# A change to a kernel

A Trainium2 kernel in Tile for eight cores. Each change is traced through the code before it is run; then its result is given, and at the end why.

## The inputs

From the reference program:

~~~python
D_MODEL = 1024
BATCH = 1
SEQ = 2048
DEPTH = 1
D_RNN = D_MODEL
RNN_BLOCKS = 16
RNN_BLOCK = D_RNN // RNN_BLOCKS
CONV_WIDTH = 4
LRU_C = 8.0
N_HEADS = 8
HEAD_DIM = D_MODEL // (2 * N_HEADS)
V_DIM = 2 * HEAD_DIM
D_QK = N_HEADS * 2 * HEAD_DIM
D_ATTN = N_HEADS * V_DIM
Q_BLOCK = 128
SPLIT_SIZES = (D_RNN, D_RNN, D_QK, D_QK, D_ATTN, D_ATTN, 2 * D_MODEL)
D_IN_TOTAL = sum(SPLIT_SIZES)
NORM_EPS = 1e-6
kernel_name = "hawk_diffattn_gated_parallel_block"
_first_inputs = setup_float32
_narrow_inputs = setup_float32
~~~

The reference program's inputs, by name, type and shape, before any split over the cores:

~~~text
x: bfloat16 [1, 2048, 1024]
pre_g: bfloat16 [1, 1024]
post_g: bfloat16 [1, 1024]
w_in: bfloat16 [1, 1024, 8192]
conv_w: bfloat16 [1, 4, 1024]
conv_b: bfloat16 [1, 1024]
lru_wa: bfloat16 [1, 16, 64, 64]
lru_ba: bfloat16 [1, 16, 64]
lru_wx: bfloat16 [1, 16, 64, 64]
lru_bx: bfloat16 [1, 16, 64]
lru_a: bfloat16 [1, 1024]
attn_lq1: bfloat16 [1, 64]
attn_lk1: bfloat16 [1, 64]
attn_lq2: bfloat16 [1, 64]
attn_lk2: bfloat16 [1, 64]
subln_g: bfloat16 [1, 128]
w_br_rnn: bfloat16 [1, 1024, 1024]
w_br_attn: bfloat16 [1, 1024, 1024]
w_out: bfloat16 [1, 1024, 1024]
~~~

## The kernel

This version passes the check below.

~~~python
import concourse.bass as bass
import concourse.tile as tile
from concourse import mybir
from concourse.kernels.custom_comms.mesh import tile_mesh_alltoall_device
from concourse.replica_groups import get_cc_xor_peer_info
ALL = ("core_a", "core_b", "hbm")
F32 = mybir.dt.float32
BF = mybir.dt.bfloat16
ACT = mybir.ActivationFunctionType
ALU = mybir.AluOpType
AX = mybir.AxisListType
GROUPS = [list(range(8))]
EPS = 1e-6
LAM_INIT = 0.2
BOUND = 64.0
THR = (BOUND * 8.0) ** 2
def input_shard_spec():
    return {
        "conv_w": (None, None, ALL),
        "conv_b": (None, ALL),
        "lru_wa": (None, ALL, None, None),
        "lru_wx": (None, ALL, None, None),
        "lru_ba": (None, ALL, None),
        "lru_bx": (None, ALL, None),
        "lru_a": (None, ALL),
    }
def kernel(tc, ins, outs):
    nc = tc.nc
    out = outs[0]
    pid = nc.sync.partition_id()
    V, S, G, T = nc.vector, nc.scalar, nc.gpsimd, nc.tensor
    from contextlib import ExitStack
    with ExitStack() as st:
        cst = st.enter_context(tc.tile_pool(name="cst", bufs=1))
        big = st.enter_context(tc.tile_pool(name="big", bufs=1))
        ov = st.enter_context(tc.tile_pool(name="ov", bufs=1))
        wk = st.enter_context(tc.tile_pool(name="wk", bufs=2))
        sm = st.enter_context(tc.tile_pool(name="sm", bufs=4))
        pp = st.enter_context(tc.tile_pool(name="pp", bufs=2, space=bass.MemoryType.PSUM))
        ps_s = st.enter_context(tc.tile_pool(name="pss", bufs=4, space=bass.MemoryType.PSUM))
        ps_o = st.enter_context(tc.tile_pool(name="pso", bufs=2, space=bass.MemoryType.PSUM))
        ET = mybir.EngineType
        man = ExitStack()
        man.enter_context(tc.manual_schedule(engines={ET.PE, ET.SP, ET.Pool}))
        PIECES = ((0, 0, 2), (0, 2, 4), (0, 4, 8), (1, 0, 4), (1, 4, 8))
        ugs = [ov.tile([128, 8, t1 - t0, 128], BF, name=f"ug{p}{t0}", offset=p * 16384 + t0 * 2048) for p, t0, t1 in PIECES]
        def ug(p, t):
            for (pp_, t0, t1), tile_ in zip(PIECES, ugs):
                if pp_ == p and t0 <= t < t1:
                    return tile_[:, :, t - t0, :]
        wgm = ov.tile([128, 8, 2048], BF, name="wgm", offset=32768)
        wA = ov.tile([128, 8, 6, 128], BF, name="wA", offset=81920)
        xo = big.tile([128, 2, 1024], BF, name="xo")
        for p in range(2):
            nc.sync.dma_start(out=xo[:, p, :], in_=ins["x"][0, bass.ds(pid * 128 + p * 1024, 128), :])
        wv = ins["w_in"].rearrange("o (t p) f -> p (o t) f", p=128)
        def load_wA(part):
            return nc.sync.dma_start(out=wA[:, :, part, :], in_=wv[:, :, bass.ds(pid * 128 + part * 1024, 128)])
        def load_wgm(c):
            c0, c1 = c
            return nc.sync.dma_start(out=wgm[:, :, c0:c1], in_=wv[:, :, 6144 + c0:6144 + c1])
        load_wgm((0, 256))
        load_wA(2)
        load_wA(3)
        wg = cst.tile([128, 2, 128], BF, name="wg")
        V.memset(wg[0:64, :, 64:128], 0.0)
        V.memset(wg[64:128, :, 0:64], 0.0)
        for i, n in enumerate(("lru_wa", "lru_wx")):
            for g in range(2):
                nc.sync.dma_start(out=wg[g * 64:(g + 1) * 64, i, g * 64:(g + 1) * 64], in_=ins[n][0, g])
        lam_in = cst.tile([128, 4, 64], BF, name="lam_in")
        for i, n in enumerate(("attn_lq1", "attn_lk1", "attn_lq2", "attn_lk2")):
            nc.sync.dma_start(out=lam_in[:, i, :], in_=ins[n][0, :].partition_broadcast(128))
        prg = cst.tile([8, 128], BF, name="prg")
        S.dma_start(out=prg[:], in_=ins["pre_g"][0].rearrange("(t p) -> t p", p=128))
        prm = cst.tile([17, 128], BF, name="prm")
        S.dma_start(out=prm[0:4, :], in_=ins["conv_w"][0])
        S.dma_start(out=prm[4:5, :], in_=ins["conv_b"][:, :])
        S.dma_start(out=prm[5:6, :], in_=ins["lru_ba"][0].rearrange("g j -> (g j)").unsqueeze(0))
        ident = cst.tile([128, 128], BF, name="ident")
        G.memset(ident[:], 1.0)
        G.affine_select(out=ident[:], in_=ident[:], pattern=[[-1, 128]], compare_op=ALU.is_equal, fill=0.0, base=0, channel_multiplier=1)
        mhalf = cst.tile([128, 8], F32, name="mhalf")
        G.memset(mhalf[:], -0.5)
        for r0, src in ((6, ins["lru_bx"][0].rearrange("g j -> (g j)").unsqueeze(0)), (7, ins["lru_a"][:, :]),
                        (8, ins["subln_g"][:, :]), (9, ins["post_g"][0].rearrange("(t p) -> t p", p=128))):
            G.dma_start(out=prm[r0:r0 + src.shape[0], :], in_=src)
        def rsqrt(dst, src, n):
            G.tensor_tensor(dst, src, mhalf[:, 0:n], ALU.pow)
        qz = big.tile([128, 2, 2048], BF, name="qz")
        kz = big.tile([128, 2, 2048], BF, name="kz")
        lo, hi = slice(0, 64), slice(64, 128)
        V.memset(kz[hi, 0, :], 0.0)
        V.memset(kz[lo, 1, :], 0.0)
        uo = big.tile([128, 2, 8, 128], BF, name="uo")
        gcol = cst.tile([128, 8], F32, name="gcol")
        ppr = pp.tile([128, 8], BF, tag="p", name="ppr")
        T.transpose(ppr[:], prg[:], ident[0:8, 0:8])
        V.tensor_copy(gcol[:], ppr[:])
        uns = []
        for p in range(2):
            ss = sm.tile([128, 2], F32, tag="ss", name="ss")
            sq = wk.tile([128, 512], BF, tag="xc", name="sq", bufs=1)
            S.activation(sq[:], xo[:, p, 0:512], ACT.Square, accum_out=ss[:, 0:1])
            sq2 = wk.tile([128, 512], BF, tag="th", name="sq2", bufs=1)
            V.scalar_tensor_tensor(sq2[:], xo[:, p, 512:1024], 1.0, xo[:, p, 512:1024], ALU.mult, ALU.mult, accum_out=ss[:, 1:2])
            ms = sm.tile([128, 1], F32, tag="ms", name="ms")
            V.tensor_scalar(ms[:], ss[:, 0:1], ss[:, 1:2], 1024.0 * EPS, ALU.add, ALU.add)
            rs = sm.tile([128, 1], F32, tag="rs", name="rs")
            rsqrt(rs[:], ms[:], 1)
            un = wk.tile([128, 1024], BF, tag="un", name="un")
            for h in range(2):
                V.tensor_scalar(un[:, h * 512:(h + 1) * 512], xo[:, p, h * 512:(h + 1) * 512], rs[:], 32.0, ALU.mult, ALU.mult)
            uns.append(un)
        with tc.collective(replica_groups=GROUPS, shared_outs=[t_[:] for t_ in ugs], sems=len(PIECES), stream="u") as cc:
            incs = []
            for k, (p, t0, t1) in enumerate(PIECES):
                pt = ps_s.tile([128, t1 - t0, 128], BF, tag="s", name="pt")
                for t in range(t0, t1):
                    T.transpose(pt[:, t - t0, :], uns[p][:, t * 128:(t + 1) * 128], ident[:])
                V.tensor_tensor(uo[:, p, t0:t1, :], pt[:], gcol[:, t0:t1].unsqueeze(2).to_broadcast([128, t1 - t0, 128]), ALU.mult)
                incs.append(cc.remote_dma_broadcast_einops(
                    ugs[k][:].rearrange("p r t k -> p r (t k)"), uo[:, p, t0:t1, :].rearrange("p t k -> p (t k)"),
                    remote_sem=cc.sems[k], repeat="R p f -> S p R f"))
            trig = cc.last_trigger.ins.name
            for k in range(len(PIECES)):
                cc.wait_inc(cc.sems[k], incs[k], acquire=[ugs[k][:]])
        late = []
        for f, arg in ((load_wA, 4), (load_wA, 5), (load_wA, 0), (load_wA, 1), (load_wgm, (256, 1024)), (load_wgm, (1024, 2048))):
            ld = f(arg)
            if not late:
                tc.add_manual_dep(ld.ins, trig, mybir.DependencyInfo(mybir.DependencyClass.Sync, mybir.DependencyReason.DATA), reason="loads after the sends")
            late.append(ld)
        xq = cst.tile([64, 2, 1024], BF, name="xq")
        uq = big.tile([128, 8, 2, 64], BF, name="uq")
        for q in range(2):
            nc.sync.dma_start(out=xq[:, q, :], in_=ins["x"][0, bass.ds(pid * 64 + 1024 + q * 512, 64), :])
            for h in range(2):
                nc.sync.dma_start(out=uq[:, h * 4:h * 4 + 4, q, :], in_=ugs[3 + h][:, bass.ds(pid // 2 + q * 4, 1), :, bass.ds(pid % 2 * 64, 64)].squeeze(1))
        post_b = cst.tile([128, 1024], BF, name="post_b")
        nc.sync.dma_start(out=post_b[:], in_=ins["post_g"][0, :].partition_broadcast(128))
        G.memset(qz[hi, 0, :], 0.0)
        G.memset(qz[lo, 1, :], 0.0)
        bones = cst.tile([128, 2], BF, name="bones")
        G.memset(bones[:], 0.0)
        G.memset(bones[0:64, 0:1], 1.0)
        G.memset(bones[64:128, 1:2], 1.0)
        onec = cst.tile([128, 1], BF, name="onec")
        G.memset(onec[:], 1.0)
        xr = big.tile([128, 3 + 2048], BF, name="xr")
        G.memset(xr[:, 0:3], 0.0)
        va = big.tile([128, 16, 129], BF, name="va")
        G.memset(va[:, :, 128:129], 1.0)
        for r in (64, 96):
            G.memset(kz[r:r + 1, 0, :], 1.0)
            G.memset(kz[r - 64:r - 63, 1, :], 1.0)
        prmf = cst.tile([128, 17], F32, name="prmf")
        ppr = pp.tile([128, 17], BF, tag="p", name="ppr")
        T.transpose(ppr[:], prm[:], ident[0:17, 0:17])
        V.tensor_copy(prmf[:], ppr[:])
        hb = cst.tile([128, 2], F32, name="hb")
        V.tensor_scalar(hb[:], prmf[:, 5:7], 0.5, None, ALU.mult)
        cwf = prmf[:, 0:4]
        ab = cst.tile([128, 4], F32, name="ab")
        S.activation(ab[:, 0:1], prmf[:, 7:8], ACT.Abs)
        S.activation(ab[:, 0:1], ab[:, 0:1], ACT.Exp, scale=-1.0)
        S.activation(ab[:, 0:1], ab[:, 0:1], ACT.Ln, bias=1.0)
        V.tensor_scalar(ab[:, 1:2], prmf[:, 7:8], -1.0, 0.0, ALU.mult, ALU.max)
        V.tensor_tensor(ab[:, 2:3], ab[:, 0:1], ab[:, 1:2], ALU.add)
        sp4 = cst.tile([128, 2], F32, name="sp4")
        V.tensor_scalar(sp4[:, 0:1], ab[:, 2:3], 4.0, None, ALU.mult)
        V.tensor_scalar(sp4[:, 1:2], ab[:, 2:3], -4.0, None, ALU.mult)
        subf = cst.tile([128, 1], F32, name="subf")
        V.tensor_scalar(subf[:], prmf[:, 8:9], (1.0 - LAM_INIT) * 0.5, None, ALU.mult)
        pg32 = cst.tile([128, 8], F32, name="pg32")
        V.tensor_scalar(pg32[:], prmf[:, 9:17], 32.0, None, ALU.mult)
        gt = big.tile([128, 2, 8, 256], BF, name="gt")
        W = {"later": lambda k, fn: fn()}
        def gm_unit(u):
            ps = pp.tile([128, 2, 256], F32, tag="p", name="ps")
            for j in range(2):
                col = (u * 2 + j) * 128
                for t in range(8):
                    T.matmul(ps[:, j, 0:128], wgm[:, t, col:col + 128], uo[:, 0, t, :], start=t == 0, stop=t == 7)
                for t in range(8):
                    T.matmul(ps[:, j, 128:256], wgm[:, t, col:col + 128], uq[:, t, :, :], start=t == 0, stop=t == 7)
                if j == 0:
                    yield
            tg = wk.tile([128, 2, 256], BF, tag="tg", name="tg", bufs=1)
            S.activation(tg[:], ps[:], ACT.Tanh, scale=0.5)
            d = (u % 4) * 2
            def evac():
                V.tensor_scalar(gt[:, u // 4, d:d + 2, :], tg[:], 0.5, 0.5, ALU.mult, ALU.add)
            W["later"](1, evac)
            yield
        def gm_half(u, p):
            ps = pp.tile([128, 2, 128], F32, tag="p", name="ps")
            for j in range(2):
                col = (u * 2 + j) * 128
                for t in range(8):
                    rhs = uo[:, 0, t, :] if p == 0 else uq[:, t, :, :]
                    T.matmul(ps[:, j, :], wgm[:, t, col:col + 128], rhs, start=t == 0, stop=t == 7)
            tg = wk.tile([128, 2, 128], BF, tag="tg", name="tg", bufs=1)
            S.activation(tg[:], ps[:], ACT.Tanh, scale=0.5)
            d = (u % 4) * 2
            def evac():
                V.tensor_scalar(gt[:, u // 4, d:d + 2, p * 128:p * 128 + 128], tg[:], 0.5, 0.5, ALU.mult, ALU.add)
            W["later"](1, evac)
        gm_half(0, 0)
        def mm(ps, part, c, ts):
            for t in ts:
                T.matmul(ps, wA[:, t, part, :], ug(c // 2, t)[:, (c % 2) * 4:(c % 2) * 4 + 4, :], start=t == 0, stop=t == 7)
        def qk_mm(tiles, p, t0, t1):
            for g in range(4):
                mm(tiles[g][:], 2 + g % 2, p * 2 + g // 2, range(t0, t1))
        def qk_evac(tiles, p):
            res = []
            for g in range(4):
                c, n = p * 2 + g // 2, g % 2
                tk = slice(c * 512, (c + 1) * 512)
                ps = tiles[g]
                sqn = wk.tile([128, 512], BF, tag="sqn", name="sqn", bufs=4)
                if n == 0:
                    V.tensor_copy(qz[lo, 0, tk], ps[lo, :])
                    V.tensor_copy(qz[hi, 1, tk], ps[hi, :])
                    V.tensor_tensor(sqn[lo, :], qz[lo, 0, tk], qz[lo, 0, tk], ALU.mult)
                    V.tensor_tensor(sqn[hi, :], qz[hi, 1, tk], qz[hi, 1, tk], ALU.mult)
                else:
                    S.copy(kz[lo, 0, tk], ps[lo, :])
                    S.copy(kz[hi, 1, tk], ps[hi, :])
                    S.activation(sqn[:], ps[:], ACT.Square)
                res.append((n, c, sqn))
            return res
        pnq = ps_o.tile([128, 16, 2, 2], F32, tag="o", name="pnq")
        def qk_norm(res):
            for n, c, sqn in res:
                for k in range(4):
                    T.matmul(pnq[:, c * 4 + k, n, :], sqn[:, k * 128:(k + 1) * 128], bones[:], start=True, stop=True)
        t0 = [ps_s.tile([128, 512], F32, tag="s", name="pqk") for _ in range(4)]
        qk_mm(t0, 0, 0, 2)
        qk_mm(t0, 0, 2, 4)
        qk_mm(t0, 0, 4, 8)
        r0 = qk_evac(t0, 0)
        t1 = [ps_s.tile([128, 512], F32, tag="s", name="pqk") for _ in range(4)]
        qk_mm(t1, 1, 0, 4)
        qk_norm(r0)
        qk_mm(t1, 1, 4, 8)
        r1 = qk_evac(t1, 1)
        sza = big.tile([128, 16, 128], BF, name="sza")
        def vza(u):
            ps = pp.tile([128, 2, 256], F32, tag="p", name="ps")
            for j in range(2):
                ti = u * 2 + j
                for t in range(8):
                    T.matmul(ps[:, j, :], ug(ti // 8, t)[:, ti % 8, :], wA[:, t, 4:6, :], start=t == 0, stop=t == 7)
            ti = u * 2
            tz = wk.tile([128, 2, 128], F32, tag="tz", name="tz")
            S.activation(tz[:], ps[:, :, 128:256], ACT.Tanh, scale=0.5)
            V.tensor_copy(va[:, ti:ti + 2, 0:128], ps[:, :, 0:128])
            V.scalar_tensor_tensor(sza[:, ti:ti + 2, :], tz[:], 1.0, ps[:, :, 128:256], ALU.add, ALU.mult)
        yrs = big.tile([128, 8, 2, 128], BF, name="yrs")
        a = ov.tile([128, 2048], F32, name="a", offset=65536)
        m2 = ov.tile([128, 2048], F32, name="m2", offset=73728)
        bb = ov.tile([128, 2048], F32, name="bb", offset=94208)
        lam_t = cst.tile([128, 64], F32, name="lam_t")
        lam_s = cst.tile([128, 4], F32, name="lam_s")
        for i in range(2):
            V.scalar_tensor_tensor(lam_t[:], lam_in[:, 2 * i, :], 1.0, lam_in[:, 2 * i + 1, :], ALU.mult, ALU.mult, accum_out=lam_s[:, i:i + 1])
        S.activation(lam_s[:, 0:2], lam_s[:, 0:2], ACT.Exp)
        V.tensor_tensor(lam_s[:, 2:3], lam_s[:, 0:1], lam_s[:, 1:2], ALU.subtract)
        lam = cst.tile([128, 1], F32, name="lam")
        V.tensor_scalar(lam[:], lam_s[:, 2:3], LAM_INIT, None, ALU.add)
        def xr_proj(c):
            ps = ps_s.tile([128, 512], F32, tag="s", name="ps")
            mm(ps[:], 0, c, range(8))
            S.copy(xr[:, 3 + c * 512:3 + (c + 1) * 512], ps[:])
            xc = wk.tile([128, 512], F32, tag="xc", name="xc", bufs=1)
            S.activation(xc[:], xr[:, c * 512:c * 512 + 512], ACT.Identity, bias=prmf[:, 4:5], scale=cwf[:, 0:1])
            for k in range(1, 3):
                V.scalar_tensor_tensor(xc[:], xr[:, c * 512 + k:c * 512 + k + 512], cwf[:, k:k + 1], xc[:], ALU.mult, ALU.add)
            xb = W[f"xb{c}"] = wk.tile([128, 512], BF, tag="xb", name="xb", bufs=3)
            V.scalar_tensor_tensor(xb[:], xr[:, c * 512 + 3:c * 512 + 515], cwf[:, 3:4], xc[:], ALU.mult, ALU.add)
        def lru(c):
            xb = W[f"xb{c}"]
            tk = slice(c * 512, (c + 1) * 512)
            pr = ps_s.tile([128, 512], F32, tag="s", name="pr")
            T.matmul(pr[:], wg[:, 0, :], xb[:], start=True, stop=True)
            tr = wk.tile([128, 512], F32, tag="tr", name="tr")
            S.activation(tr[:], pr[:], ACT.Tanh, bias=hb[:, 0:1], scale=0.5)
            pi = ps_s.tile([128, 512], F32, tag="s", name="pi")
            T.matmul(pi[:], wg[:, 1, :], xb[:], start=True, stop=True)
            ti_ = wk.tile([128, 512], BF, tag="ti", name="ti_")
            S.activation(ti_[:], pi[:], ACT.Tanh, bias=hb[:, 1:2], scale=0.5)
            S.activation(a[:, tk], tr[:], ACT.Exp, bias=sp4[:, 1:2], scale=sp4[:, 1:2])
            th = wk.tile([128, 512], F32, tag="th", name="th", bufs=1)
            S.activation(th[:], tr[:], ACT.Tanh, bias=sp4[:, 0:1], scale=sp4[:, 0:1])
            (V if c == 3 else G).tensor_tensor(tr[:], a[:, tk], a[:, tk], ALU.mult)
            V.scalar_tensor_tensor(m2[:, tk], tr[:], 1.0, th[:], ALU.add, ALU.mult)
            V.scalar_tensor_tensor(bb[:, tk], ti_[:], 1.0, xb[:], ALU.add, ALU.mult)
        for step in ("x0", "v0", "x1", "v1", "x2", "n", "l0", "v2", "x3", "v3", "l1", "o", "g1", "l2", "v4", "w", "l3", "v5", "v6", "g2", "v7"):
            if step[0] == "v":
                vza(int(step[1]))
            elif step[0] == "x":
                xr_proj(int(step[1]))
            elif step[0] == "l":
                lru(int(step[1]))
            elif step[0] == "g":
                for _ in gm_unit(int(step[1])):
                    pass
            elif step == "n":
                qk_norm(r1)
                nm1 = cst.tile([128, 4], BF, name="nm1")
                V.tensor_reduce(nm1[:].rearrange("p (n c) -> p n c", n=2), pnq[:].rearrange("p t n c -> p n c t"), AX.X, ALU.max)
            elif step == "o":
                pk = ps_o.tile([2, 2, 128], BF, tag="o", name="pk")
                for n in range(2):
                    T.transpose(pk[:, n, :], nm1[:, n * 2:n * 2 + 2], ident[:])
                nm2 = cst.tile([2, 4], F32, name="nm2")
                V.tensor_reduce(nm2[:, 0:2], pk[:], AX.X, ALU.max)
                V.tensor_tensor(nm2[:, 2:3], nm2[:, 0:1], nm2[:, 1:2], ALU.mult)
                okb = cst.tile([2, 1], BF, name="okb")
                V.tensor_scalar(okb[:], nm2[:, 2:3], THR, None, ALU.is_le)
            else:
                pk2 = ps_o.tile([1, 1], F32, tag="o", name="pk2")
                T.matmul(pk2[:], okb[:], bones[0:2, 0:1], start=True, stop=True)
                oki = cst.tile([1, 1], mybir.dt.int32, name="oki")
                V.tensor_copy(oki[:], pk2[:])
        S.activation(m2[:], m2[:], ACT.Sqrt)
        man.close()
        nok = nc.values_load(oki[0:1, 0:1], min_val=0, max_val=2)
        with tc.If(nok < 2, preferred_fallthrough_block=False):
            nmz = big.tile([128, 2, 128], BF, name="nmz")
            V.memset(nmz[:], 0.0)
            for i in range(16):
                qs = slice(i * 128, (i + 1) * 128)
                nk = (i + 1) * 128
                nch = (nk + 511) // 512
                mx = sm.tile([128, 2, 4], F32, tag="mx", name="mx")
                for c in range(2):
                    for ch in range(nch):
                        w = min(512, nk - ch * 512)
                        ps = pp.tile([128, 512], F32, tag="p", name="ps")
                        last = ch == nch - 1
                        T.matmul(ps[:, 0:w], qz[:, c, qs], kz[:, c, ch * 512:ch * 512 + w], start=True, stop=True)
                        if last:
                            dm = wk.tile([128, 128], F32, tag="dm", name="dm", bufs=1)
                            V.tensor_copy(dm[:], ps[:, w - 128:w])
                            G.affine_select(out=dm[:], in_=dm[:], pattern=[[-1, 128]], compare_op=ALU.is_ge, fill=-3e38, base=0, channel_multiplier=1)
                            V.reduce_max(mx[:, c, ch:ch + 1], dm[:], axis=AX.X)
                            if w > 128:
                                m1 = sm.tile([128, 1], F32, tag="m1", name="m1")
                                V.reduce_max(m1[:], ps[:, 0:w - 128], axis=AX.X)
                                V.tensor_tensor(mx[:, c, ch:ch + 1], mx[:, c, ch:ch + 1], m1[:], ALU.max)
                        else:
                            V.reduce_max(mx[:, c, ch:ch + 1], ps[:], axis=AX.X)
                nf = sm.tile([128, 2], F32, tag="nf", name="nf")
                V.tensor_reduce(nf[:], mx[:, :, 0:nch], AX.X, ALU.max, negate=True)
                for c in range(2):
                    r = 64 - 64 * c
                    V.tensor_copy(nmz[:, c, r:r + 1], nf[:, c:c + 1])
                    V.tensor_tensor(nmz[:, c, r + 32:r + 33], nf[:, c:c + 1], nmz[:, c, r:r + 1], ALU.subtract)
                    pm = ps_o.tile([128, 128], BF, tag="o", name="pm")
                    T.transpose(pm[:], nmz[:, c, :], ident[:])
                    for rr in (r, r + 32):
                        V.tensor_copy(qz[rr:rr + 1, c, qs], pm[rr:rr + 1, :])
        man2 = ExitStack()
        man2.enter_context(tc.manual_schedule(engines={ET.PE, ET.SP, ET.DVE}))
        pending = []
        def later(k, fn):
            if W.get("now"):
                fn()
            else:
                pending.append([k, fn])
        def tick():
            due = [p for p in pending if p[0] <= 1]
            pending[:] = [[k - 1, fn] for k, fn in pending if k > 1]
            for _, fn in due:
                fn()
        W["later"] = later
        def prod(c):
            tk = slice(c * 512, (c + 1) * 512)
            bm = G.tensor_tensor(bb[:, tk], bb[:, tk], m2[:, tk], ALU.mult)
            tc.add_manual_dep(bm.ins, W["mask"], mybir.DependencyInfo(mybir.DependencyClass.NoSync, mybir.DependencyReason.DATA), reason="behind the masks")
        def scan(c):
            tk = slice(c * 512, (c + 1) * 512)
            h = m2
            V.tensor_tensor_scan(h[:, tk], a[:, tk], bb[:, tk], 0.0 if c == 0 else h[:, c * 512 - 1:c * 512], ALU.mult, ALU.add)
        def exchange():
            W["yrv"] = ov.tile([128, 8, 2, 128], BF, name="yrv", offset=90112)
            tile_mesh_alltoall_device(
                tc, W["yrv"][:].rearrange("p r a k -> p r (a k)"), yrs[:].rearrange("p r a k -> p r (a k)"), replica_groups=GROUPS, stream="r")
            for n, o, src in (("wbr", 0, "w_br_rnn"), ("wba", 16384, "w_br_attn"), ("wo", 65536, "w_out")):
                W[n] = ov.tile([128, 8, 1024], BF, name=n, offset=o)
                nc.sync.dma_start(out=W[n][:], in_=ins[src].rearrange("o (t p) f -> p (o t) f", p=128))
        def zr_proj(c):
            tk = slice(c * 512, (c + 1) * 512)
            ps = pp.tile([128, 512], F32, tag="p", name="ps")
            mm(ps[:], 1, c, range(4))
            yield
            mm(ps[:], 1, c, range(4, 8))
            tz2 = wk.tile([128, 512], F32, tag="tz2", name="tz2", bufs=1)
            S.activation(tz2[:], ps[:], ACT.Tanh, scale=0.5)
            def evac():
                V.scalar_tensor_tensor(tz2[:], tz2[:], 1.0, ps[:], ALU.add, ALU.mult)
                ydst = yrs[:, c * 4:c * 4 + 4, 0, :] if c < 2 else yrs[:, :, 1, (c - 2) * 64:(c - 2) * 64 + 64]
                ns = 4 if c < 2 else 8
                V.scalar_tensor_tensor(
                    ydst, m2[:, tk].rearrange("p (s k) -> p s k", s=ns), 0.25,
                    tz2[:].rearrange("p (s k) -> p s k", s=ns), ALU.mult, ALU.mult)
                if c == 3:
                    exchange()
            later(1, evac)
            yield
        gmi = [None]
        def gms():
            for u in range(3, 8):
                yield from gm_unit(u)
        def rnn():
            g = gmi[0] = gms()
            gm_half(0, 1)
            yield
            for k in range(6):
                if k >= 2:
                    prod(k - 2)
                next(g)
                yield
            for c in range(4):
                scan(c)
                yield from zr_proj(c)
        def br_r(p, pl=pp, tg_="p"):
            if p == 0:
                W["trg"] = ov.tile([128, 8, 256], BF, name="trg", offset=81920)
            pk_ = slice(p * 128, (p + 1) * 128)
            for d4 in range(2):
                ps = pl.tile([128, 4, 128], F32, tag=tg_, name="ps")
                for j in range(4):
                    dt = d4 * 4 + j
                    for e in range(8):
                        T.matmul(ps[:, j, :], W["wbr"][:, e, dt * 128:(dt + 1) * 128], W["yrv"][:, e, p, :], start=e == 0, stop=e == 7)
                    if j == 1:
                        yield
                V.tensor_tensor(W["trg"][:, d4 * 4:d4 * 4 + 4, pk_], ps[:], gt[:, 0, d4 * 4:d4 * 4 + 4, pk_], ALU.mult)
                yield
        yas = [big.tile([128, 8, w], BF, name=f"yas{p}") for p, w in enumerate((128, 64, 64))]
        yav = [big.tile([128, 8, w], BF, name=f"yav{p}") for p, w in enumerate((128, 64, 64))]
        def send(p, ot, og, r0, nr):
            with tc.collective(replica_groups=GROUPS, shared_outs=[og[:]], sems=2, stream=f"o{p}") as cc:
                for arm in tc.SwitchCoreId([ET.Pool], n=256):
                    me = arm.logical % 8
                    to = get_cc_xor_peer_info(arm.logical, me, node_id_4=arm.node_id_4)
                    for n in range(2):
                        cs = slice(n * 512, (n + 1) * 512)
                        cc.remote_dma(og[:, me, cs], ot[:, cs], remote_sem=cc.sems[n], pid=to.peer_pid,
                                      routing_id=to.peer_routing_id, dma_engine_mask=to.peer_dma_mask)
                    if me == 0:
                        inc = sum(
                            bin(get_cc_xor_peer_info(arm.logical ^ r, r, node_id_4=arm.node_id_4).peer_dma_mask).count("1")
                            for r in range(8))
                        for n in range(2):
                            cc.wait_inc(cc.sems[n], inc, acquire=[og[:, :, n * 512:(n + 1) * 512]])
            with tc.If(pid == 0, preferred_fallthrough_block=True):
                for n in range(2):
                    cs = slice(n * 512, (n + 1) * 512)
                    nc.sync.dma_start(
                        out=out[0, r0:r0 + nr, cs].rearrange("(r k) f -> k r f", r=8), in_=og[:, :, cs]
                    )
        def tail0(p=0):
            pk_ = slice(p * 128, (p + 1) * 128)
            mT = ov.tile([128, 8, 128], BF, name=f"mT{p}", offset=86016 + p * 2048)
            for d4 in range(2):
                ps = pp.tile([128, 4, 128], F32, tag="p", name="ps")
                for j in range(4):
                    dt = d4 * 4 + j
                    for e in range(8):
                        T.matmul(ps[:, j, :], W["wba"][:, e, dt * 128:(dt + 1) * 128], yav[p][:, e, :], start=e == 0, stop=e == 7)
                    if j == 1:
                        yield
                tm = wk.tile([128, 4, 128], F32, tag="tz2", name="tm", bufs=1)
                V.tensor_tensor(tm[:], ps[:], gt[:, 1, d4 * 4:d4 * 4 + 4, pk_], ALU.mult)
                V.tensor_tensor(mT[:, d4 * 4:d4 * 4 + 4, :], tm[:], W["trg"][:, d4 * 4:d4 * 4 + 4, pk_], ALU.add)
                yield
            yy = ov.tile([128, 2, 512], F32, name="yy", offset=94208)
            s2 = sm.tile([128, 4], F32, tag="s2", name="s2")
            ysq = wk.tile([128, 512], BF, tag="xc", name="ysq", bufs=1)
            yf = yy[:].rearrange("p n f -> p (n f)")
            for n, (c0, w) in enumerate(((0, 512), (512, 512))):
                cs = slice(c0, c0 + w)
                ps = pp.tile([128, 512], F32, tag="p", name="ps")
                for dt in range(8):
                    T.matmul(ps[:, 0:w], mT[:, dt, :], W["wo"][:, dt, cs], start=dt == 0, stop=dt == 7)
                    if dt == 3:
                        yield
                S.activation(ysq[:, 0:w], ps[:, 0:w], ACT.Square, accum_out=s2[:, n:n + 1])
                def evac(cs=cs, ps=ps, w=w):
                    V.scalar_tensor_tensor(yf[:, cs], ps[:, 0:w], 32.0, post_b[:, cs], ALU.mult, ALU.mult)
                later(1, evac)
                yield
            ms = sm.tile([128, 1], F32, tag="ms", name="ms")
            V.tensor_scalar(ms[:], s2[:, 1:2], s2[:, 0:1], 1024.0 * EPS, ALU.add, ALU.add)
            rs = sm.tile([128, 1], F32, tag="rs", name="rs")
            rsqrt(rs[:], ms[:], 1)
            ot = wk.tile([128, 1024], BF, tag="un", name="ot")
            def fin():
                for n in range(2):
                    cs = slice(n * 512, (n + 1) * 512)
                    V.scalar_tensor_tensor(ot[:, cs], yy[:, n, :], rs[:], xo[:, p, cs], ALU.mult, ALU.add)
            later(2, fin)
            def out_():
                og = ov.tile([128, 8, 1024], BF, name="og0", offset=32768)
                send(0, ot, og, 0, 1024)
            later(4, out_)
            yield
        def tailT(p):
            k0 = 64 + p * 64
            pk_ = slice(k0, k0 + 64)
            mT = ov.tile([128, 8, 64], BF, name=f"mT{p}", offset=87040 + p * 1024)
            for d4 in range(2):
                ps = ps_s.tile([128, 4, 64], F32, tag="s", name="ps")
                for j in range(4):
                    dt = d4 * 4 + j
                    for e in range(8):
                        T.matmul(ps[:, j, :], W["wba"][:, e, dt * 128:(dt + 1) * 128], yav[p][:, e, :], start=e == 0, stop=e == 7)
                tm = wk.tile([128, 4, 64], F32, tag="tz2", name="tm", bufs=1)
                V.tensor_tensor(tm[:], ps[:], gt[:, 1, d4 * 4:d4 * 4 + 4, pk_], ALU.mult)
                V.tensor_tensor(mT[:, d4 * 4:d4 * 4 + 4, :], tm[:], W["trg"][:, d4 * 4:d4 * 4 + 4, pk_], ALU.add)
                yield
            banks = [ps_s.tile([128, 4, 64], F32, tag="s", name="ps") for _ in range(2)]
            for dh in range(2):
                for eh in range(2):
                    for j in range(4):
                        e0 = (eh * 4 + j) * 128
                        for dt in range(dh * 4, dh * 4 + 4):
                            T.matmul(banks[eh][:, j, :], W["wo"][:, dt, e0:e0 + 128], mT[:, dt, :],
                                     start=dt == 0 and j == 0, stop=dt == 7, skip_group_check=True)
                if dh == 0:
                    yield
            yts, sqs = [], []
            for eh in range(2):
                ps = banks[eh]
                sqT = wk.tile([128, 4, 64], BF, tag="sqT", name="sqT")
                S.activation(sqT[:], ps[:], ACT.Square)
                yT = wk.tile([128, 4, 64], BF, tag="yT", name="yT")
                V.tensor_tensor(yT[:], ps[:], pg32[:, eh * 4:eh * 4 + 4].unsqueeze(2).to_broadcast([128, 4, 64]), ALU.mult)
                yts.append(yT)
                sqs.append(sqT)
            yield
            py = pp.tile([64, 1024], BF, tag="p", name="py")
            pq = pp.tile([64, 1], F32, tag="p", name="pq")
            for eh in range(2):
                for j in range(4):
                    T.matmul(pq[:], sqs[eh][:, j, :], onec[:], start=eh == 0 and j == 0, stop=eh == 1 and j == 3)
                for j in range(4):
                    e0 = (eh * 4 + j) * 128
                    T.transpose(py[:, e0:e0 + 128], yts[eh][:, j, :], ident[:])
            ms = sm.tile([64, 1], F32, tag="ms", name="ms")
            V.tensor_scalar(ms[:], pq[:], 1.0, 1024.0 * EPS, ALU.mult, ALU.add)
            rs = sm.tile([64, 1], F32, tag="rs", name="rs")
            G.tensor_tensor(rs[:], ms[:], mhalf[0:64, 0:1], ALU.pow)
            yield
            ot = wk.tile([64, 1024], BF, tag="un", name="ot")
            xres = xq[:, p - 1, :]
            for n in range(2):
                cs = slice(n * 512, (n + 1) * 512)
                V.scalar_tensor_tensor(ot[:, cs], py[:, cs], rs[:], xres[:, cs], ALU.mult, ALU.add)
            og = ov.tile([64, 8, 1024], BF, name=f"og{p}", offset=49152 if p == 1 else 0)
            send(p, ot, og, 512 + p * 512, 512)
            yield
        batches = [(i, j0, min(2, i + 1 - j0)) for i in range(16) for j0 in range(0, i + 1, 2)]
        pts, pos = {}, {}
        def emit_S(b):
            i, j0, n = batches[b]
            qs = slice(i * 128, (i + 1) * 128)
            ps = ps_s.tile([128, 2, 2, 128], F32, tag="s", name="ps")
            for jj in range(n):
                j = j0 + jj
                for c in range(2):
                    T.matmul(ps[:, jj, c, :], kz[:, c, j * 128:(j + 1) * 128], qz[:, c, qs], start=True, stop=True)
            pt = wk.tile([128, 2, 2, 128], BF, tag="pt", name="pt", bufs=6)
            S.activation(pt[:, 0:n], ps[:, 0:n], ACT.Exp, scale=0.125)
            if j0 + n == i + 1:
                af = G.affine_select(out=pt[:, n - 1], in_=pt[:, n - 1], pattern=[[0, 2], [1, 128]], compare_op=ALU.is_ge, fill=0.0, base=0, channel_multiplier=-1)
                W["mask"] = af.ins.name
            pts[b] = pt
        def emit_AV(b):
            i, j0, n = batches[b]
            if j0 == 0:
                pos[i] = ps_o.tile([128, 2, 256], F32, tag="o", name="po")
            po, pt = pos[i], pts.pop(b)
            for jj in range(n):
                j = j0 + jj
                for c in range(2):
                    T.matmul(po[:, c, 0:129], pt[:, jj, c, :], va[:, j, :], start=j == 0 and c == 0, stop=j == i, skip_group_check=True)
            if j0 + n < i + 1:
                return None
            ri = sm.tile([128, 2], F32, tag="ri", name="ri")
            V.reciprocal(ri[:], po[:, :, 128])
            l2 = sm.tile([128, 1], F32, tag="l2", name="l2")
            V.tensor_tensor(l2[:], ri[:, 1:2], lam[:], ALU.mult)
            t2 = wk.tile([128, 128], F32, tag="t2", name="t2")
            V.tensor_scalar(t2[:], po[:, 1, 0:128], l2[:], None, ALU.mult)
            o = wk.tile([128, 128], F32, tag="o", name="o", bufs=4)
            V.scalar_tensor_tensor(o[:], po[:, 0, 0:128], ri[:, 0:1], t2[:], ALU.mult, ALU.subtract)
            ss = sm.tile([128, 1], F32, tag="ss", name="ss")
            V.scalar_tensor_tensor(t2[:], o[:], 1.0, o[:], ALU.mult, ALU.mult, accum_out=ss[:])
            ms = sm.tile([128, 1], F32, tag="ms", name="ms")
            V.tensor_scalar(ms[:], ss[:], 1.0 / 128, EPS, ALU.mult, ALU.add)
            rs = sm.tile([128, 1], F32, tag="rs", name="rs")
            rsqrt(rs[:], ms[:], 1)
            ya = wk.tile([128, 128], BF, tag="ya", name="ya", bufs=4)
            def gate():
                V.scalar_tensor_tensor(ya[:], o[:], rs[:], sza[:, i, :], ALU.mult, ALU.mult)
            later(2, gate)
            return ya
        def emit_T(i, ya):
            pm = pp.tile([128, 128], BF, tag="p", name="pm")
            T.transpose(pm[:], ya[:], ident[:])
            if i < 8:
                V.tensor_scalar(yas[0][:, i, :], pm[:], subf[:], None, ALU.mult)
            else:
                r2 = (i % 4) * 2
                V.tensor_scalar(yas[i // 4 - 1][:, r2:r2 + 2, :], pm[:].rearrange("p (s k) -> p s k", s=2), subf[:], None, ALU.mult)
            if i in (7, 11, 15):
                q = {7: 0, 11: 1, 15: 2}[i]
                tile_mesh_alltoall_device(tc, yav[q][:], yas[q][:], replica_groups=GROUPS, stream=f"a{q}")
        def chain():
            yield from rnn()
            yield from gmi[0]
            yield from br_r(0)
            yield from tail0()
        fill = chain()
        pend = []
        AHEAD = 3
        nb = len(batches)
        cost = [n + 1 + (2 if i < 4 else 0) for i, _, n in batches]
        used, done, total = 0, 0, 32
        span = sum(cost[:-4])
        for b in range(AHEAD):
            emit_S(b)
        for b in range(nb):
            if b + AHEAD < nb:
                emit_S(b + AHEAD)
            used += cost[b]
            while done < min(total, total * used // span):
                next(fill, None)
                done += 1
            ya = emit_AV(b)
            tick()
            pend = [(d - 1, i, y) for d, i, y in pend]
            while pend and pend[0][0] <= 0:
                emit_T(*pend.pop(0)[1:])
            if ya is not None:
                pend.append((5, batches[b][0], ya))
        for _ in fill:
            pass
        r1_, t1_, t2_ = br_r(1, ps_s, "s"), tailT(1), tailT(2)
        next(r1_)
        tick()
        next(r1_)
        tick()
        next(r1_)
        tick()
        for _, i, y in pend:
            emit_T(i, y)
        for g in (r1_, t1_, t1_, t1_, t2_, t1_, t2_, t1_, t2_, t1_, t2_, t2_, t2_):
            next(g)
            tick()
        man2.close()
~~~

## The check

Each version is built for the chip and then run in the instruction-level simulator with its race detector on. The run must end, and the outputs must be finite and agree with the reference within bounds. A version can fail by a data race, a semaphore race, a deadlock, NaN or inf, wrong values, a read of memory that it has not written, or a refusal by the build. The simulator fills memory that was never written with NaN and refuses most reads of bytes that still belong to an earlier tile. Tile gives a tile its slot at its first write; tiles of one tag take their slots in the order in which the code first writes them, while other ready work may be reordered; a deadlock over slots is found when the kernel is built.

## Change 1, to the kernel above

~~~diff
--- before.py
+++ after.py
@@ -87,11 +87,9 @@
             G.dma_start(out=prm[r0:r0 + src.shape[0], :], in_=src)
         def rsqrt(dst, src, n):
             G.tensor_tensor(dst, src, mhalf[:, 0:n], ALU.pow)
-        qz = big.tile([128, 2, 2048], BF, name="qz")
-        kz = big.tile([128, 2, 2048], BF, name="kz")
+        qz = big.tile([128, 2048], BF, name="qz")
+        kz = big.tile([128, 2048], BF, name="kz")
         lo, hi = slice(0, 64), slice(64, 128)
-        V.memset(kz[hi, 0, :], 0.0)
-        V.memset(kz[lo, 1, :], 0.0)
         uo = big.tile([128, 2, 8, 128], BF, name="uo")
         gcol = cst.tile([128, 8], F32, name="gcol")
         ppr = pp.tile([128, 8], BF, tag="p", name="ppr")
@@ -139,8 +137,8 @@
                 nc.sync.dma_start(out=uq[:, h * 4:h * 4 + 4, q, :], in_=ugs[3 + h][:, bass.ds(pid // 2 + q * 4, 1), :, bass.ds(pid % 2 * 64, 64)].squeeze(1))
         post_b = cst.tile([128, 1024], BF, name="post_b")
         nc.sync.dma_start(out=post_b[:], in_=ins["post_g"][0, :].partition_broadcast(128))
-        G.memset(qz[hi, 0, :], 0.0)
-        G.memset(qz[lo, 1, :], 0.0)
+        osl = big.tile([128, 16, 128], BF, name="osl")
+        G.memset(osl[:], 0.0)
         bones = cst.tile([128, 2], BF, name="bones")
         G.memset(bones[:], 0.0)
         G.memset(bones[0:64, 0:1], 1.0)
@@ -151,9 +149,6 @@
         G.memset(xr[:, 0:3], 0.0)
         va = big.tile([128, 16, 129], BF, name="va")
         G.memset(va[:, :, 128:129], 1.0)
-        for r in (64, 96):
-            G.memset(kz[r:r + 1, 0, :], 1.0)
-            G.memset(kz[r - 64:r - 63, 1, :], 1.0)
         prmf = cst.tile([128, 17], F32, name="prmf")
         ppr = pp.tile([128, 17], BF, tag="p", name="ppr")
         T.transpose(ppr[:], prm[:], ident[0:17, 0:17])
@@ -221,13 +216,10 @@
                 ps = tiles[g]
                 sqn = wk.tile([128, 512], BF, tag="sqn", name="sqn", bufs=4)
                 if n == 0:
-                    V.tensor_copy(qz[lo, 0, tk], ps[lo, :])
-                    V.tensor_copy(qz[hi, 1, tk], ps[hi, :])
-                    V.tensor_tensor(sqn[lo, :], qz[lo, 0, tk], qz[lo, 0, tk], ALU.mult)
-                    V.tensor_tensor(sqn[hi, :], qz[hi, 1, tk], qz[hi, 1, tk], ALU.mult)
+                    V.tensor_copy(qz[:, tk], ps[:])
+                    V.tensor_tensor(sqn[:], qz[:, tk], qz[:, tk], ALU.mult)
                 else:
-                    S.copy(kz[lo, 0, tk], ps[lo, :])
-                    S.copy(kz[hi, 1, tk], ps[hi, :])
+                    S.copy(kz[:, tk], ps[:])
                     S.activation(sqn[:], ps[:], ACT.Square)
                 res.append((n, c, sqn))
             return res
@@ -329,40 +321,54 @@
         man.close()
         nok = nc.values_load(oki[0:1, 0:1], min_val=0, max_val=2)
         with tc.If(nok < 2, preferred_fallthrough_block=False):
-            nmz = big.tile([128, 2, 128], BF, name="nmz")
-            V.memset(nmz[:], 0.0)
             for i in range(16):
                 qs = slice(i * 128, (i + 1) * 128)
                 nk = (i + 1) * 128
                 nch = (nk + 511) // 512
-                mx = sm.tile([128, 2, 4], F32, tag="mx", name="mx")
-                for c in range(2):
+                po = ps_o.tile([128, 2, 256], F32, tag="o", name="po")
+                for c, rows in enumerate((lo, hi)):
+                    mx = sm.tile([128, 4], F32, tag="mx", name="mx")
+                    pss = []
                     for ch in range(nch):
                         w = min(512, nk - ch * 512)
-                        ps = pp.tile([128, 512], F32, tag="p", name="ps")
-                        last = ch == nch - 1
-                        T.matmul(ps[:, 0:w], qz[:, c, qs], kz[:, c, ch * 512:ch * 512 + w], start=True, stop=True)
-                        if last:
+                        ps = ps_s.tile([128, 512], F32, tag="s", name="ps")
+                        pss.append((ps, w))
+                        T.matmul(ps[:, 0:w], qz[rows, qs], kz[rows, ch * 512:ch * 512 + w], start=True, stop=True)
+                        if ch == nch - 1:
                             dm = wk.tile([128, 128], F32, tag="dm", name="dm", bufs=1)
                             V.tensor_copy(dm[:], ps[:, w - 128:w])
                             G.affine_select(out=dm[:], in_=dm[:], pattern=[[-1, 128]], compare_op=ALU.is_ge, fill=-3e38, base=0, channel_multiplier=1)
-                            V.reduce_max(mx[:, c, ch:ch + 1], dm[:], axis=AX.X)
+                            V.reduce_max(mx[:, ch:ch + 1], dm[:], axis=AX.X)
                             if w > 128:
                                 m1 = sm.tile([128, 1], F32, tag="m1", name="m1")
                                 V.reduce_max(m1[:], ps[:, 0:w - 128], axis=AX.X)
-                                V.tensor_tensor(mx[:, c, ch:ch + 1], mx[:, c, ch:ch + 1], m1[:], ALU.max)
+                                V.tensor_tensor(mx[:, ch:ch + 1], mx[:, ch:ch + 1], m1[:], ALU.max)
                         else:
-                            V.reduce_max(mx[:, c, ch:ch + 1], ps[:], axis=AX.X)
-                nf = sm.tile([128, 2], F32, tag="nf", name="nf")
-                V.tensor_reduce(nf[:], mx[:, :, 0:nch], AX.X, ALU.max, negate=True)
-                for c in range(2):
-                    r = 64 - 64 * c
-                    V.tensor_copy(nmz[:, c, r:r + 1], nf[:, c:c + 1])
-                    V.tensor_tensor(nmz[:, c, r + 32:r + 33], nf[:, c:c + 1], nmz[:, c, r:r + 1], ALU.subtract)
-                    pm = ps_o.tile([128, 128], BF, tag="o", name="pm")
-                    T.transpose(pm[:], nmz[:, c, :], ident[:])
-                    for rr in (r, r + 32):
-                        V.tensor_copy(qz[rr:rr + 1, c, qs], pm[rr:rr + 1, :])
+                            V.reduce_max(mx[:, ch:ch + 1], ps[:], axis=AX.X)
+                    nf = sm.tile([128, 1], F32, tag="nf", name="nf")
+                    V.tensor_reduce(nf[:], mx[:, 0:nch], AX.X, ALU.max, negate=True)
+                    V.tensor_scalar(nf[:], nf[:], 0.125, None, ALU.mult)
+                    for ch, (ps, w) in enumerate(pss):
+                        ex = wk.tile([128, 512], BF, tag="un", name="ex")
+                        S.activation(ex[:, 0:w], ps[:, 0:w], ACT.Exp, bias=nf[:], scale=0.125)
+                        if ch == nch - 1:
+                            G.affine_select(out=ex[:, w - 128:w], in_=ex[:, w - 128:w], pattern=[[-1, 128]], compare_op=ALU.is_ge, fill=0.0, base=0, channel_multiplier=1)
+                        for k in range(w // 128):
+                            j = ch * 4 + k
+                            pm = pp.tile([128, 128], BF, tag="p", name="pm")
+                            T.transpose(pm[:], ex[:, k * 128:(k + 1) * 128], ident[:])
+                            pj = wk.tile([128, 128], BF, tag="ya", name="pj", bufs=4)
+                            V.tensor_copy(pj[:], pm[:])
+                            T.matmul(po[:, c, 0:129], pj[:], va[:, j, :], start=j == 0 and c == 0, stop=j == i, skip_group_check=True)
+                ri = sm.tile([128, 2], F32, tag="ri", name="ri")
+                V.reciprocal(ri[:], po[:, :, 128])
+                l2 = sm.tile([128, 1], F32, tag="l2", name="l2")
+                V.tensor_tensor(l2[:], ri[:, 1:2], lam[:], ALU.mult)
+                t2 = wk.tile([128, 128], F32, tag="t2", name="t2")
+                V.tensor_scalar(t2[:], po[:, 1, 0:128], l2[:], None, ALU.mult)
+                V.scalar_tensor_tensor(osl[:, i, :], po[:, 0, 0:128], ri[:, 0:1], t2[:], ALU.mult, ALU.subtract)
+            V.memset(qz[:], 0.0)
+            V.memset(va[:, :, 0:128], 0.0)
         man2 = ExitStack()
         man2.enter_context(tc.manual_schedule(engines={ET.PE, ET.SP, ET.DVE}))
         pending = []
@@ -377,13 +383,10 @@
             for _, fn in due:
                 fn()
         W["later"] = later
-        def prod(c):
-            tk = slice(c * 512, (c + 1) * 512)
-            bm = G.tensor_tensor(bb[:, tk], bb[:, tk], m2[:, tk], ALU.mult)
-            tc.add_manual_dep(bm.ins, W["mask"], mybir.DependencyInfo(mybir.DependencyClass.NoSync, mybir.DependencyReason.DATA), reason="behind the masks")
         def scan(c):
             tk = slice(c * 512, (c + 1) * 512)
             h = m2
+            V.tensor_tensor(bb[:, tk], bb[:, tk], m2[:, tk], ALU.mult)
             V.tensor_tensor_scan(h[:, tk], a[:, tk], bb[:, tk], 0.0 if c == 0 else h[:, c * 512 - 1:c * 512], ALU.mult, ALU.add)
         def exchange():
             W["yrv"] = ov.tile([128, 8, 2, 128], BF, name="yrv", offset=90112)
@@ -419,19 +422,19 @@
             g = gmi[0] = gms()
             gm_half(0, 1)
             yield
-            for k in range(6):
-                if k >= 2:
-                    prod(k - 2)
-                next(g)
-                yield
             for c in range(4):
+                if c < 3:
+                    for _ in range(2):
+                        next(g)
+                        yield
                 scan(c)
                 yield from zr_proj(c)
-        def br_r(p, pl=pp, tg_="p"):
+        def br_r(p, pls=((pp, "p"), (pp, "p"))):
             if p == 0:
                 W["trg"] = ov.tile([128, 8, 256], BF, name="trg", offset=81920)
             pk_ = slice(p * 128, (p + 1) * 128)
             for d4 in range(2):
+                pl, tg_ = pls[d4]
                 ps = pl.tile([128, 4, 128], F32, tag=tg_, name="ps")
                 for j in range(4):
                     dt = d4 * 4 + j
@@ -565,20 +568,21 @@
             og = ov.tile([64, 8, 1024], BF, name=f"og{p}", offset=49152 if p == 1 else 0)
             send(p, ot, og, 512 + p * 512, 512)
             yield
-        batches = [(i, j0, min(2, i + 1 - j0)) for i in range(16) for j0 in range(0, i + 1, 2)]
+        batches = [(i, j0, min(4, i + 1 - j0)) for i in range(16) for j0 in range(0, i + 1, 4)]
         pts, pos = {}, {}
         def emit_S(b):
             i, j0, n = batches[b]
             qs = slice(i * 128, (i + 1) * 128)
-            ps = ps_s.tile([128, 2, 2, 128], F32, tag="s", name="ps")
+            ps = [ps_s.tile([128, 4, 128], F32, tag="s", name="ps") for _ in range(2)]
             for jj in range(n):
                 j = j0 + jj
-                for c in range(2):
-                    T.matmul(ps[:, jj, c, :], kz[:, c, j * 128:(j + 1) * 128], qz[:, c, qs], start=True, stop=True)
-            pt = wk.tile([128, 2, 2, 128], BF, tag="pt", name="pt", bufs=6)
-            S.activation(pt[:, 0:n], ps[:, 0:n], ACT.Exp, scale=0.125)
+                for c, rows in enumerate((lo, hi)):
+                    T.matmul(ps[c][:, jj, :], kz[rows, j * 128:(j + 1) * 128], qz[rows, qs], start=True, stop=True)
+            pt = wk.tile([128, 2, 4, 128], BF, tag="pt", name="pt", bufs=4)
+            for c in range(2):
+                S.activation(pt[:, c, 0:n], ps[c][:, 0:n], ACT.Exp, scale=0.125)
             if j0 + n == i + 1:
-                af = G.affine_select(out=pt[:, n - 1], in_=pt[:, n - 1], pattern=[[0, 2], [1, 128]], compare_op=ALU.is_ge, fill=0.0, base=0, channel_multiplier=-1)
+                af = G.affine_select(out=pt[:, :, n - 1], in_=pt[:, :, n - 1], pattern=[[0, 2], [1, 128]], compare_op=ALU.is_ge, fill=0.0, base=0, channel_multiplier=-1)
                 W["mask"] = af.ins.name
             pts[b] = pt
         def emit_AV(b):
@@ -589,7 +593,7 @@
             for jj in range(n):
                 j = j0 + jj
                 for c in range(2):
-                    T.matmul(po[:, c, 0:129], pt[:, jj, c, :], va[:, j, :], start=j == 0 and c == 0, stop=j == i, skip_group_check=True)
+                    T.matmul(po[:, c, 0:129], pt[:, c, jj, :], va[:, j, :], start=j == 0 and c == 0, stop=j == i, skip_group_check=True)
             if j0 + n < i + 1:
                 return None
             ri = sm.tile([128, 2], F32, tag="ri", name="ri")
@@ -597,7 +601,7 @@
             l2 = sm.tile([128, 1], F32, tag="l2", name="l2")
             V.tensor_tensor(l2[:], ri[:, 1:2], lam[:], ALU.mult)
             t2 = wk.tile([128, 128], F32, tag="t2", name="t2")
-            V.tensor_scalar(t2[:], po[:, 1, 0:128], l2[:], None, ALU.mult)
+            V.scalar_tensor_tensor(t2[:], po[:, 1, 0:128], l2[:], osl[:, i, :], ALU.mult, ALU.subtract)
             o = wk.tile([128, 128], F32, tag="o", name="o", bufs=4)
             V.scalar_tensor_tensor(o[:], po[:, 0, 0:128], ri[:, 0:1], t2[:], ALU.mult, ALU.subtract)
             ss = sm.tile([128, 1], F32, tag="ss", name="ss")
@@ -627,13 +631,15 @@
             yield from gmi[0]
             yield from br_r(0)
             yield from tail0()
+            yield from r1_
+        r1_ = br_r(1, ((pp, "p"), (ps_s, "s")))
         fill = chain()
         pend = []
-        AHEAD = 3
+        AHEAD = 2
         nb = len(batches)
-        cost = [n + 1 + (2 if i < 4 else 0) for i, _, n in batches]
-        used, done, total = 0, 0, 32
-        span = sum(cost[:-4])
+        cost = [n + 2 + (2 if i < 4 else 0) for i, _, n in batches]
+        used, done, total = 0, 0, 34
+        span = sum(cost[:-2])
         for b in range(AHEAD):
             emit_S(b)
         for b in range(nb):
@@ -649,19 +655,17 @@
             while pend and pend[0][0] <= 0:
                 emit_T(*pend.pop(0)[1:])
             if ya is not None:
-                pend.append((5, batches[b][0], ya))
-        for _ in fill:
-            pass
-        r1_, t1_, t2_ = br_r(1, ps_s, "s"), tailT(1), tailT(2)
+                pend.append((3, batches[b][0], ya))
+        t1_, t2_ = tailT(1), tailT(2)
         next(r1_)
         tick()
-        next(r1_)
+        next(t1_)
         tick()
-        next(r1_)
+        next(t1_)
         tick()
         for _, i, y in pend:
             emit_T(i, y)
-        for g in (r1_, t1_, t1_, t1_, t2_, t1_, t2_, t1_, t2_, t1_, t2_, t2_, t2_):
+        for g in (r1_, t1_, t1_, t1_, t1_, t2_, t2_, t2_, t2_, t2_, t2_):
             next(g)
             tick()
         man2.close()
~~~

### Trace

1. Hunks in order.
   - `qz` and `kz` shrink from `[128, 2, 2048]` to `[128, 2048]`, and the zero and one fills of their spare halves go.
   - `osl` `[128, 16, 128]` BF arrives in pool `big`, zeroed on Pool.
   - `qk_evac` copies whole 128-partition tiles.
   - The `tc.If` body becomes a full attention, with tags `s`, `un`, `ya`, `p` and `o`. It fills `osl`, then zeroes `qz` and `va[:, :, 0:128]`.
   - `prod` goes; its multiply moves into `scan` on Vector.
   - `rnn` is re-paced, and `br_r` takes one pool per half.
   - Batches grow from 2 to 4 key blocks. `emit_S` uses two `s` tiles and K=64 operands; `pt` has 4 buffers.
   - `emit_AV` folds `osl` into `t2`.
   - `chain` appends `yield from r1_`, with `total` 34, `AHEAD` 2 and a `pend` delay of 3.
   - The draining loop over `fill` goes, and the closing order of `r1_`, `t1_`, `t2_` changes.

2. Head split. Rows 0–63 hold head half 0 and rows 64–127 half 1. The old zero halves made K=128 equal to K=64, and `kz[rows, ...]` against `qz[rows, ...]` gives the same product. Lo and hi are different row tiles. Could they write one bank together? `ps = [ps_s.tile(...) for _ in range(2)]` gives each its own tile of 4·128·4 = 2048 bytes, one whole bank. The Trainium skill's PSUM page warns of different row tiles in one bank; here the banks differ. A bank changes row tile only after the Exp that reads it has released it. Closed.

3. Slots of tag `s`: 4 buffers. `emit_S(0)` and `emit_S(1)` take all four. `emit_S(2)` in trip b=0 needs two, which the Exps of batch 0 free; those wait only for batch 0 matmuls already ahead on PE. `pt` has three live of 4. No cycle.

4. The If body. For i=15, `nch` is 4, so `pss` holds four `s` tiles for c=0. They are released after their Exps, before c=1 takes four. `po` starts with c=0, j=0; c=1 at j=0 has no start, finds clear bits and overwrites, the idiom the skill's PSUM page allows for disjoint columns. The affine condition is query minus key ≥ 0 on the last 128 keys, which is causal. Afterwards `qz`=0 makes every score 0 and each Exp 1. The ones column of `va` gives a positive denominator and the values give 0.

5. Sign of the fold: `t2 = po1*l2 - osl`, then `o = po0*ri - t2 = po0*ri - po1*l2 + osl`. On the usual path `osl` is 0 from `G.memset(osl[:], 0.0)`. `t2` takes one PSUM tensor, one SBUF tensor and a pointer scalar, so the one-PSUM-input rule holds. Closed.

6. `scan`: `bb*m2` for slice c runs before the scan overwrites `m2` at that slice, and the seed is column c·512−1, written by scan c−1. DVE is in manual order and Tile adds the dependencies. Closed.

7. Yields of `chain`.
   - `rnn`: 1 after `gm_half`, 6 from `next(g)`, and 2 in each of four `zr_proj`, making 15.
   - `gms` has 5 units of 2, 6 used, so 4 remain: 19.
   - `br_r(0)`: a yield at `j == 1` and one after the multiply, per half, 4 in all: 23.
   - `tail0`: 4, then 4, then 1: 32.
   - Thus steps 33 and 34 are the first two yields of `r1_`.

8. Is 34 reached? The batch list has 40 entries. The cost is 136 blocks + 80 + 8 = 224. The last two cost 6 each, so `span` is 212. After b=37 `used` is 212 and `done` is 34; `min(total, ...)` stops it there. At b=3 `used` is 26 and 34·26//212 = 4, while b=2 gave 18 and 2, so that trip takes two steps. Step 3 ends unit 3 and step 4 is `scan(0)` with the first half of `zr_proj(0)`; nothing clashes. `fill` stays suspended inside `r1_`, so a direct `next(r1_)` simply resumes it.

9. State of `r1_` on leaving the loop: half `d4=0` is done. `W["trg"][:, 0:4, 128:256]` is written by `V.tensor_tensor(W["trg"][:, d4 * 4:d4 * 4 + 4, pk_], ...)`. Half `d4=1` has not begun.

10. Closing order by hand.
    - `next(r1_)`, the third: takes an `s` tile, runs j=0 and 1, and stops at `if j == 1: yield`. No write of `trg`.
    - First `next(t1_)`: `tailT(1)`, `k0`=128, `pk_`=128:192, `d4=0`. It reads `trg[:, 0:4, 128:192]`, written in step 9.
    - Second `next(t1_)`: `d4=1`. `V.tensor_tensor(mT[:, 4:8, :], tm[:], W["trg"][:, 4:8, 128:192], ALU.add)` is emitted.
    - Then the pending `emit_T`, and only now the fourth `next(r1_)`, first in the closing list, which runs j=2 and 3 and writes `trg[:, 4:8, 128:256]`.

11. Could anything else have written that block? `br_r(0)` creates `trg` and writes only columns 0:128. No other line writes `trg`. In the old order the fourth `r1_` stood ahead of the first `t1_`; the new one places two `t1_` before it.

12. Could scheduling repair it? DVE is under `tc.manual_schedule(engines={ET.PE, ET.SP, ET.DVE})`, so the read stays in front. A write traced later is a write after read and cannot feed it.

13. What lies there: `trg` sits at offset 81920 in `ov`, spanning 4096 bytes, inside the range of `wA` from 81920 to 94208. The unwritten block under the name `trg` therefore holds bytes of the earlier tile `wA`, filled by the weight loads. The read meets bytes that `trg` never wrote.

14. Remaining counts: `t1_` is advanced 2+4 = 6 times and `t2_` 6 times, matching the six yields of `tailT`; `r1_` gets 2+2 = 4. No StopIteration arises. `osl` adds 4 KiB while `qz` and `kz` release 8 KiB, and `pt` grows from 6 to 8 KiB, so space shrinks.

15. Weighing: the attention rewrite, slots and fold close. The read of `trg[:, 4:8, 128:192]` ahead of its only writer is certain on every schedule and on every input. The expected first failure is that read being refused as bytes belonging to another tile.

Verdict before the run: it reads memory that it has not written, or goes out of bounds (chance of passing: 3 in 100).

### Result

The version read memory that it had not written, or went out of bounds.

~~~text
concourse.bass_interp.WorkerFailure: Worker process crashed during simulation: 1 (exit code 1), 2 (exit code 1), 3 (exit code 1), 6 (exit code 1), 7 (exit code 1), 8 (exit code 1)
Worker 1 raised RuntimeError: Attempt to read data for sbuf tensor trg_4063 (id: 755) accessed memory that's potentially conflicting with
- wA_128 (line 52, id: 12)
(The other workers' errors are in this exception's `raised`, and on stderr.)
~~~

## Trying a fix

Steps 10 to 13 found this fault. The refused `trg_4063` read is the second `next(t1_)` reading `trg[:, 4:8, 128:192]` before the fourth `next(r1_)` writes it. The block still belongs to `wA_128`, the weights at offset 81920. The repair must finish `r1_` before `t1_` starts.

~~~diff
--- before.py
+++ after.py
@@ -660,4 +660,6 @@
         next(r1_)
         tick()
+        next(r1_)
+        tick()
         next(t1_)
         tick()
@@ -666,5 +668,5 @@
         for _, i, y in pend:
             emit_T(i, y)
-        for g in (r1_, t1_, t1_, t1_, t1_, t2_, t2_, t2_, t2_, t2_, t2_):
+        for g in (t1_, t1_, t1_, t1_, t2_, t2_, t2_, t2_, t2_, t2_):
             next(g)
             tick()
~~~

Both halves of `trg` for columns 128 to 255 are now written before either read in `tailT(1)`. The counts stay at 4, 6 and 6 advances, with 14 closing ticks. No tile grows, and the `s` tile of `br_r(1)` is released earlier. The gate of block 15 still fires on the first closing tick, before its `emit_T`. The remaining risk is a fault that the early crash hid, in `tailT(2)` or the final sends. Chance of passing: 88 in 100.

The patched version passed the check.

The pass confirms that `trg` is complete before `tailT(1)` reads it; it was not run on a chip. It is a cure, since the real producer now comes first. The repair did not have to finish `r1_` before `t1_` starts, as the text before the run says: the first `next(t1_)` reads only `trg[:, 0:4, 128:192]`, which is written by then, so it is enough that the fourth `next(r1_)` stands ahead of the second `next(t1_)`. Both early `next(t1_)` calls stay ahead of the pending `emit_T`. Only the placing of the last step of `br_r(1)`, its matmuls for j = 2 and 3 and their multiply, after the pending `emit_T` is given up. No other place needs mending.

## Why change 1 failed

The rule, from the code: each slice of `trg` must be written by `br_r` before `tail0` or `tailT` reads it. The order of the `next` calls decides that, because Tile takes its dependencies from the order of the code: a write emitted after the read can only wait for it, whether Vector is in manual order or not. Before the change, three `next(r1_)` calls and the `r1_` that began the closing tuple all stood ahead of the first `t1_`. On a chip (not run) the failing order would feed stale weight bytes into `mT`, hence wrong output values.

The trace in hindsight. Steps 10 to 13 decided it. The recount confirms 32 yields before `r1_`, cost 224, `span` 212, and 34 steps by b=37. The pass of the patched version settles that the new attention, the slots and the re-paced filler meet the check on the tested inputs; whether the If body ran is not shown.

To carry over. When generators that write and read one tile are advanced by hand in a new order, count the advances and check that each slice's writer is emitted before its reader, on any engine and under any schedule. On a tile laid over an older one the early read meets the older tile's bytes.
